# A change to a kernel

A Trainium2 kernel in Tile. Each change is traced through the code before it is run; then its result is given, and at the end why.

## The inputs

From the reference program:

~~~python
D_MODEL = 2048
BATCH = 1
SEQ = 256
DEPTH = 2
DEC_BATCH = 8
DEC_SEQ = 4
PAST_LEN = 2048
PAGE_SIZE = 128
N_MIXERS = 2
N_CONV_LAYERS = (DEPTH + 1) // 2
N_SSM_LAYERS = DEPTH // 2
N_META = 16
D_CONV = D_MODEL
CONV_WIDTH = 3
SSM_GROUP_WIDTH = 16
SSM_GROUPS = D_MODEL // SSM_GROUP_WIDTH
SSM_STATE = 64
D_FF = 4 * D_MODEL
NORM_EPS = 1e-6
kernel_name = "hybrid_shortconv_s5_decoder_step"
~~~

The reference program's inputs, by name, type and shape:

~~~text
x_prompt: float32 [1, 256, 2048]
x_sample: float32 [8, 4, 2048]
state_conv: float32 [1, 8, 2, 2048]
state_ssm_re: float32 [1, 8, 128, 64]
state_ssm_im: float32 [1, 8, 128, 64]
meta_tokens: float32 [16, 2048]
norm_mixer: float32 [2, 2048]
norm_mlp: float32 [2, 2048]
norm_final: float32 [2048]
conv_w_in: float32 [1, 2048, 6144]
conv_w: float32 [1, 3, 2048]
conv_w_out: float32 [1, 2048, 2048]
ssm_lambda_re: float32 [1, 128, 64]
ssm_lambda_im: float32 [1, 128, 64]
ssm_log_step: float32 [1, 128]
ssm_b_re: float32 [1, 128, 64, 16]
ssm_b_im: float32 [1, 128, 64, 16]
ssm_c_re: float32 [1, 128, 16, 64]
ssm_c_im: float32 [1, 128, 16, 64]
ssm_d: float32 [1, 2048]
ssm_glu_w_a: float32 [1, 2048, 2048]
ssm_glu_w_b: float32 [1, 2048, 2048]
mlp_w_up: float32 [2, 2048, 8192]
mlp_w_down: float32 [2, 8192, 2048]
~~~

## The kernel

This version passes the check below. Parts that the changes do not touch are left out, as marked.

~~~python
import math
from contextlib import ExitStack
import concourse.bass as bass
import concourse.tile as tile
from concourse import mybir
from concourse.masks import make_identity
F32 = mybir.dt.float32
F32R = mybir.dt.float32r
I32 = mybir.dt.int32
AF = mybir.ActivationFunctionType
ALU = mybir.AluOpType
PSUM = bass.MemoryType.PSUM
DRAM = bass.MemoryType.DRAM
P = 128
D = 2048
DFF = 8192
NT = D // P
NK = 76
NP = 68
NS = 8
NM = 4
NL = NK - NM
N0 = 4 * NK
N1 = 4 * NL
EPS = 1e-6
LOOK = 2
NRAW = 4
PARTS = (6, 10)
NPHASE1 = 4
class WeightStream:
    def __init__(self, nc, pool, slots):
        self.nc, self.pool, self.slots = nc, pool, slots
        self.raw, self.split = {}, {}
        self.idx = 0
        self.ndma = 0
        self.nprep = 0
    def dma_to(self, n):
        while self.ndma < min(n, len(self.slots)):
            r = self.pool.tile([P, 2, 512], F32, tag="raw", name="raw", bufs=NRAW)
            self.nc.sync.dma_start(out=r, in_=self.slots[self.ndma][0])
            self.raw[self.ndma] = r
            self.ndma += 1
    def prep_to(self, n):
        while self.nprep < min(n, len(self.slots)):
            i = self.nprep
            self.dma_to(i + 1)
            r = self.raw.pop(i)
            hi = self.pool.tile([P, 2, 512], F32R, tag="whi", name="whi", bufs=3)
            lo = self.pool.tile([P, 2, 512], F32R, tag="wlo", name="wlo", bufs=3)
            self.nc.scalar.activation(out=hi, in_=r, func=AF.Copy)
            eng = self.nc.gpsimd if self.slots[i][1] == "pool" else self.nc.vector
            eng.tensor_tensor(out=lo, in0=r, in1=hi.bitcast(F32), op=ALU.subtract)
            self.split[i] = (hi, lo)
            self.nprep += 1
    def take(self):
        i = self.idx
        self.prep_to(i + LOOK + 1)
        self.dma_to(i + LOOK + 1 + NRAW)
        self.idx += 1
        return self.split.pop(i)
def build(ctx, tc, I, O, dbg=None):
    nc = tc.nc
    V, S, G, T = nc.vector, nc.scalar, nc.gpsimd, nc.tensor
    cp = ctx.enter_context(tc.tile_pool(name="cp", bufs=1))
    wp = ctx.enter_context(tc.tile_pool(name="wp", bufs=1))
    rp = ctx.enter_context(tc.tile_pool(name="rp", bufs=1))
    tp = ctx.enter_context(tc.tile_pool(name="tp", bufs=2))
    pp = ctx.enter_context(tc.tile_pool(name="pp", bufs=1, space=PSUM))
    dp = ctx.enter_context(tc.tile_pool(name="dp", bufs=1, space=DRAM))
    ctx.enter_context(tc.manual_schedule())
    def psum():
        return pp.tile([P, 512], F32, tag="ps", name="ps", bufs=7)
    def psum1():
        return pp.tile([P, 512], F32, tag="px", name="px", bufs=1)
    slots = []
    def wslot(w, k0, c0, eng="dve"):
        slots.append((w[k0 * P:(k0 + 2) * P, c0:c0 + 512].rearrange("(t p) c -> p t c", p=P), eng))
    def wgroup(w, kts, c0, eng="dve"):
        for k0 in range(kts[0], kts[-1] + 1, 2):
            wslot(w, k0, c0, eng)
    KALL = list(range(NT))
    K1 = list(range(PARTS[0]))
    K2 = list(range(PARTS[0], NT))
    def wmlp(l):
        up, down = I["mlp_w_up"][l], I["mlp_w_down"][l]
        for f in range(9):
            if f < 8:
                for mg in range(2):
                    wgroup(up, KALL, f * 1024 + mg * 512)
            if f > 0:
                for mg in range(4):
                    wgroup(down, list(range((f - 1) * 8, f * 8)), mg * 512)
# ... lines 93 to 107 left out
    W = WeightStream(nc, wp, slots)
    tasks = []
    bg = []
    heavy = [True]
    def later(fn, delay=1, front=False):
        if front:
            i = 0
            while i < len(tasks) and tasks[i][2]:
                i += 1
            tasks.insert(i, (W.idx + delay, fn, True))
        else:
            tasks.append((W.idx + delay, fn, False))
    pend = []
    def run_pend():
        p = pend[:]
        pend.clear()
        for f in reversed(p):
            f()
    def pop_tasks(n):
        run_pend()
        if tasks and tasks[0][2] and tasks[0][0] <= W.idx:
            tasks.pop(0)[1]()
            if heavy[0]:
                return
        k = 0
        i = 0
        while i < len(tasks) and k < n:
            if not tasks[i][2] and tasks[i][0] <= W.idx:
                tasks.pop(i)[1]()
                k += 1
            else:
                i += 1
    def flush():
        while tasks or pend:
            run_pend()
            if tasks:
                tasks.pop(0)[1]()
    def group(kts, rhs, n, rate=1, fast=False):
        ps = [psum() for _ in range(4)]
        def mm(m, kk, si, hi, lo):
            xh, xl = rhs(kts[si + kk])
            o = ps[m][:, :n]
            wh, wl = hi[:, kk, m * P:(m + 1) * P], lo[:, kk, m * P:(m + 1) * P]
            T.matmul(out=o, lhsT=wh, rhs=xh, start=si == 0 and kk == 0, stop=False)
            T.matmul(out=o, lhsT=wh, rhs=xl, start=False, stop=False)
            T.matmul(out=o, lhsT=wl, rhs=xh, start=False, stop=si + 2 >= len(kts) and kk == 1)
        for si in range(0, len(kts), 2):
            while si == 0 and len(tasks) > 3 and tasks[3][2]:
                tasks.pop(0)[1]()
            hi, lo = W.take()
            if si + 2 >= len(kts):
                order = [(m, kk) for m in range(4) for kk in range(2)]
            else:
                order = [(m, kk) for kk in range(2) for m in range(4 if si else 3)]
                if si == 0:
                    order += [(3, 0), (3, 1)]
            for m, kk in order[:4]:
                mm(m, kk, si, hi, lo)
            pop_tasks(rate)
            for m, kk in order[4:]:
                mm(m, kk, si, hi, lo)
            if len(tasks) > 5 or fast:
                pop_tasks(rate)
            else:
                run_pend()
            if bg:
                f = bg.pop(0)
                if f is not None:
                    f()
        return ps
    ident = cp.tile([P, P], F32, name="ident")
    ones = cp.tile([P, P], F32, name="ones")
    pv = cp.tile([P, P], F32, name="pv")
    a4 = cp.tile([P, 4, 64], F32, name="a4")
    h = cp.tile([P, NT, N0], F32, name="h")
    acc = cp.tile([P, N0], F32, name="acc")
    rstd = cp.tile([P, N0], F32, name="rstd")
    rstd2 = cp.tile([P, N0], F32, name="rstd2")
    one1 = cp.tile([P, 1], F32, name="one1")
    MIX, MLP, FIN, CONV = 0, 32, 64, 80
    def pcol(base, t):
        return pv[:, base + t:base + t + 1]
    V.memset(one1, 1.0)
    V.memset(ones, 1.0)
    make_identity(nc, ident)
    wc = tp.tile([P, 1], F32, tag="warm", name="wc")
    S.activation(out=wc, in_=one1, func=AF.Sqrt)
    xin = rp.tile([P, 2 * 8 * N0], F32, tag="HID", name="xin", bufs=2)
    xin2 = rp.tile([P, 2 * 8 * N0], F32, tag="HID", name="xin2", bufs=2)
    xc = [xin[:, 0:4096].rearrange("p (j c) -> p j c", j=4), xin2[:, 0:4096].rearrange("p (j c) -> p j c", j=4)]
    big = rp.tile([P, 12000], F32, tag="BIG", name="big")
    vyr = rp.tile([P, 2112], F32, tag="VYR", name="vyr")
    past = big[:, 6400:6656].rearrange("p (t r) -> p t r", t=NT)
    ncv = big[:, 6656:6944].rearrange("p (t r) -> p t r", t=NT)
    meta = I["meta_tokens"].rearrange("(k j) d -> k j d", j=4)
    xpr = I["x_prompt"][0].rearrange("(k j) d -> k j d", j=4)
    xsm = I["x_sample"]
    prow = xin[:, 4096:4096 + P]
    prow2 = xin[:, 4096 + P:4096 + 2 * P]
    def load_xp(c, n):
        nc.sync.dma_start(out=xc[c // 1024][NM:NP, :, c % 1024:c % 1024 + n], in_=xpr[:, :, c:c + n])
    load_xp(0, 256)
    nc.sync.dma_start(out=prow[0:32], in_=I["norm_mixer"].rearrange("l (t p) -> (l t) p", p=P))
    W.dma_to(1)
    load_xp(256, 256)
    load_xp(512, 512)
    W.dma_to(2)
    load_xp(1024, 512)
    W.dma_to(3)
    load_xp(1536, 512)
    W.dma_to(NRAW)
    for hf in range(2):
        G.dma_start(out=xc[hf][0:NM], in_=meta[:, :, hf * 1024:hf * 1024 + 1024])
        G.dma_start(out=xc[hf][NP:NK], in_=xsm[:, :, hf * 1024:hf * 1024 + 1024])
    G.dma_start(out=prow2[0:32], in_=I["norm_mlp"].rearrange("l (t p) -> (l t) p", p=P))
    G.dma_start(out=prow2[32:48], in_=I["norm_final"].rearrange("(t p) -> t p", p=P))
    G.dma_start(out=prow2[48:96], in_=I["conv_w"][0].rearrange("w (t p) -> (w t) p", p=P))
    scv = big[:16, 4096:4096 + D]
    for b in range(2):
        G.dma_start(out=scv[b * NS:(b + 1) * NS, :], in_=I["state_conv"][0][:, b, :])
    def cols(ap, n):
        v = ap.rearrange("p (j k) -> p j k", j=4)
        return v[:, :, v.shape[2] - n // 4:]
    def square_acc(t, n, eng=None):
        hv, av = cols(h[:, t, :], n), cols(acc[:, :n], n)
        if t == 0:
            S.activation(out=av, in_=hv, func=AF.Square)
            return
        sq = tp.tile([P, N0], F32, tag="sq", name="sq")
        S.activation(out=cols(sq[:, :n], n), in_=hv, func=AF.Square)
        pend.append(lambda: (eng or V).tensor_tensor(out=acc[:, :n], in0=acc[:, :n], in1=sq[:, :n], op=ALU.add))
    def norm_tile(x, t, n, base, eng=None):
        square_acc(t, n, eng)
        hv = cols(h[:, t, :], n)
        xh, xl = cols(x[:, 0, t, :n], n), cols(x[:, 1, t, :n], n)
        g = pcol(base, t)
        S.activation(out=xh, in_=hv, func=AF.Copy, scale=g)
        pend.append(lambda: V.scalar_tensor_tensor(out=xl, in0=hv, scalar=g, in1=xh.bitcast(F32),
                                                   op0=ALU.mult, op1=ALU.subtract))
    def rsqrt_from(ps, s, y, out, then=None):
        V.tensor_scalar(out=s, in0=ps, scalar1=1.0 / D, scalar2=EPS, op0=ALU.mult, op1=ALU.add)
        S.activation(out=out, in_=s, func=AF.Sqrt)
        def rest():
            V.reciprocal(out=y, in_=out)
            V.tensor_tensor(out=out, in0=y, in1=y, op=ALU.mult)
            V.scalar_tensor_tensor(out=out, in0=out, scalar=-0.5, in1=s, op0=ALU.mult, op1=ALU.mult)
            V.scalar_tensor_tensor(out=out, in0=out, scalar=1.5, in1=y, op0=ALU.add, op1=ALU.mult)
            if then is not None:
                then()
        pend.append(rest)
    def make_rstd(n, then=None):
        ps = psum1()
        T.matmul(out=ps[:, :n], lhsT=ones, rhs=acc[:, :n], start=True, stop=True)
        s = tp.tile([P, N0], F32, tag="sq", name="ns")
        y = tp.tile([P, N0], F32, tag="sq", name="ny")
        rsqrt_from(ps[:, :n], s[:, :n], y[:, :n], rstd[:, :n], then)
    xs = rp.tile([P, 2, NT, N0], F32R, tag="XS", name="xs")
    def params():
        ps = psum1()
        T.transpose(out=ps[:, :32], in_=prow[:32], identity=ident[:32, :32])
        V.tensor_copy(out=pv[:, :32], in_=ps[:, :32])
    def params2():
        ps = psum1()
        T.transpose(out=ps[:, :96], in_=prow2[:96], identity=ident[:96, :96])
        pend.append(lambda: V.tensor_copy(out=pv[:, 32:], in_=ps[:, :96]))
    def load_x(t, ps):
        for j in range(4):
            T.transpose(out=ps[:, j * NK:(j + 1) * NK],
                        in_=xc[t // 8][:NK, j, (t % 8) * P:(t % 8 + 1) * P], identity=ident[:NK, :NK])
        def copy():
            V.tensor_copy(out=h[:, t, :], in_=ps[:, :N0])
            norm_tile(xs, t, N0, MIX, G)
        pend.append(copy)
    for t in range(2):
        load_x(t, psum())
    params()
    run_pend()
    W.prep_to(1)
    for t in range(2, 6):
        load_x(t, psum())
        run_pend()
    W.prep_to(2)
    for t in range(6, 8):
        load_x(t, psum())
        run_pend()
    for t in range(8, NT):
        later(lambda t=t: load_x(t, psum1()), 1)
    later(params2, 7)
    def load_past():
        ps = psum1()
        for t in range(NT):
            T.transpose(out=ps[:, t * 16:(t + 1) * 16], in_=scv[:, t * P:(t + 1) * P], identity=ident[:16, :16])
        pend.append(lambda: V.tensor_copy(out=past, in_=ps[:, :256].rearrange("p (t r) -> p t r", t=NT)))
    def rstd_conv():
        make_rstd(N0, lambda: V.tensor_tensor(out=rstd2, in0=rstd, in1=rstd, op=ALU.mult))
    d_wk = dp.tile([2, 64, P, 64], F32, name="d_wk")
    d_c = dp.tile([2, 64, P, 16], F32, name="d_c")
    d_m1 = dp.tile([NT, 2, 64, 4, 2, 64], F32, name="d_m1")
    d_m2 = dp.tile([NT, 2, 64, 4, 2, 64], F32, name="d_m2")
    d_t = dp.tile([4, 16, P, 4, 16], F32, name="d_t")
    def prep_tasks():
        L = []
        st = {}
        LOG2E = 1.4426950408889634
        LN2H, LN2L = 0.693359375, -2.12194440e-4
        MAGIC = 12582912.0
        TWO_PI_A, TWO_PI_B = 6.28125, 1.9340515136718750e-3
        TWO_PI_C = 2 * math.pi - TWO_PI_A - TWO_PI_B
        EXPC = [1.0 / math.factorial(k) for k in range(9)]
        def nat(i, n=64):
            return st["vy"][:, i * 64:i * 64 + n]
        def t_alloc():
            st["vy"] = rp.tile([P, 2112], F32, tag="VYR", name="nat")
            st["big"] = rp.tile([P, 12000], F32, tag="BIG", name="prep")
            bg_ = st["big"]
            G.dma_start(out=nat(0), in_=I["ssm_lambda_re"][0])
            G.dma_start(out=nat(1), in_=I["ssm_lambda_im"][0])
            G.dma_start(out=nat(2, 1), in_=I["ssm_log_step"].rearrange("o g -> g o"))
            G.dma_start(out=nat(30, 16), in_=I["ssm_d"][0].rearrange("(g c) -> g c", c=16))
            G.dma_start(out=bg_[:, 0:1024], in_=I["ssm_b_re"][0].rearrange("g p c -> g (p c)"))
            G.dma_start(out=bg_[:, 1024:2048], in_=I["ssm_b_im"][0].rearrange("g p c -> g (p c)"))
        L.append(t_alloc)
        L += [None] * 3
        def vexp(x, out, ta, tb, tcc):
            V.tensor_scalar(out=ta, in0=x, scalar1=-87.0, scalar2=88.0, op0=ALU.max, op1=ALU.min)
            V.tensor_scalar(out=tb, in0=ta, scalar1=LOG2E, scalar2=MAGIC, op0=ALU.mult, op1=ALU.add)
            V.tensor_scalar(out=tb, in0=tb, scalar1=-MAGIC, scalar2=None, op0=ALU.add)
            V.scalar_tensor_tensor(out=ta, in0=tb, scalar=-LN2H, in1=ta, op0=ALU.mult, op1=ALU.add)
            V.scalar_tensor_tensor(out=ta, in0=tb, scalar=-LN2L, in1=ta, op0=ALU.mult, op1=ALU.add)
            V.tensor_scalar(out=tcc, in0=ta, scalar1=EXPC[8], scalar2=None, op0=ALU.mult)
            for k in range(7, 0, -1):
                V.scalar_tensor_tensor(out=tcc, in0=tcc, scalar=EXPC[k], in1=ta, op0=ALU.add, op1=ALU.mult)
            V.tensor_scalar(out=tcc, in0=tcc, scalar1=1.0, scalar2=None, op0=ALU.add)
            V.tensor_scalar(out=tb.bitcast(I32), in0=tb, scalar1=127.0, scalar2=8388608.0, op0=ALU.add, op1=ALU.mult)
            V.tensor_tensor(out=out, in0=tcc, in1=tb, op=ALU.mult)
        def t_exp():
            vexp(nat(2, 1), nat(3, 1), nat(4, 1), nat(5, 1), nat(6, 1))
            V.tensor_scalar(out=nat(7), in0=nat(0), scalar1=nat(3, 1), scalar2=None, op0=ALU.mult)
            vexp(nat(7), nat(24), nat(4), nat(5), nat(6))
        def t_trig():
# ... lines 348 to 354 left out
            V.tensor_scalar(out=r, in0=r, scalar1=-3.1415925, scalar2=3.1415925, op0=ALU.max, op1=ALU.min)
            S.activation(out=nat(25), in_=r, func=AF.Sin)
            V.scalar_tensor_tensor(out=n_, in0=r, scalar=-1.0, in1=r, op0=ALU.mult, op1=ALU.max)
            V.tensor_scalar(out=n_, in0=n_, scalar1=-1.0, scalar2=math.pi / 2, op0=ALU.mult, op1=ALU.add)
            S.activation(out=nat(26), in_=n_, func=AF.Sin)
        def cmul(o, a, b):
            t = nat(4)
            G.tensor_tensor(out=nat(o), in0=nat(a), in1=nat(b), op=ALU.mult)
            G.tensor_tensor(out=t, in0=nat(a + 1), in1=nat(b + 1), op=ALU.mult)
            G.tensor_tensor(out=nat(o), in0=nat(o), in1=t, op=ALU.subtract)
            G.tensor_tensor(out=nat(o + 1), in0=nat(a), in1=nat(b + 1), op=ALU.mult)
            G.tensor_tensor(out=t, in0=nat(a + 1), in1=nat(b), op=ALU.mult)
            G.tensor_tensor(out=nat(o + 1), in0=nat(o + 1), in1=t, op=ALU.add)
        def t_abar():
# ... lines 369 to 381 left out
            V.tensor_tensor(out=nat(7), in0=nr, in1=li, op=ALU.mult)
            V.tensor_tensor(out=nat(6), in0=nat(6), in1=nat(7), op=ALU.subtract)
            V.tensor_tensor(out=nat(17), in0=nat(6), in1=nat(27), op=ALU.mult)
        def t_pow():
            cmul(10, 8, 8)
            cmul(12, 10, 8)
            cmul(14, 10, 10)
            for n in range(1, 4):
                cmul(16 + 2 * n, 14 + 2 * n, 8)
        def t_a4():
            ps = psum1()
            for ri in range(2):
                T.transpose(out=ps[:64, ri * P:(ri + 1) * P], in_=nat(14 + ri), identity=ident)
            T.transpose(out=ps[:16, 256:256 + P], in_=nat(30, 16), identity=ident)
            V.tensor_copy(out=nat(28, P)[:16], in_=ps[:16, 256:256 + P])
            for g2 in range(2):
                sl = slice(g2 * 64, g2 * 64 + 64)
                re = ps[:64, 0:P].rearrange("p (q g) -> p q g", g=2)[:, :, g2]
                im = ps[:64, P:2 * P].rearrange("p (q g) -> p q g", g=2)[:, :, g2]
# ... lines 401 to 405 left out
        def t_w(ri, tau):
            bg_ = st["big"]
            b = [bg_[:, x * 1024:(x + 1) * 1024].rearrange("g (p c) -> g p c", c=16) for x in range(2)]
            tmp = bg_[:, 2048:3072].rearrange("g (p c) -> g p c", c=16)
            wb = bg_[:, 3072:7168].rearrange("g (p t c) -> g p t c", t=4, c=16)
            e = [nat(16 + 2 * tau + x).unsqueeze(2).to_broadcast([P, 64, 16]) for x in range(2)]
            o = wb[:, :, tau, :]
            G.tensor_tensor(out=o, in0=b[ri], in1=e[0], op=ALU.mult)
            G.tensor_tensor(out=tmp, in0=b[1 - ri], in1=e[1], op=ALU.mult)
            G.tensor_tensor(out=o, in0=o, in1=tmp, op=ALU.subtract if ri == 0 else ALU.add)
        def t_wm(ri, tau):
            bg_ = st["big"]
            wb = bg_[:, 3072:7168].rearrange("g (p t c) -> g p t c", t=4, c=16)
            mb = bg_[:, 7168:11264].rearrange("g (j c p) -> g j c p", j=4, c=16)
            S.activation(out=mb[:, 3 - tau], in_=wb[:, :, tau, :].rearrange("g p c -> g c p"), func=AF.Copy)
        def t_wout(ri):
            bg_ = st["big"]
            G.dma_start(out=d_wk[ri].rearrange("p g x -> g p x"),
                        in_=bg_[:, 3072:7168].rearrange("g (p x) -> g p x", p=64))
        def t_m1out(ri, a):
            for g in (2 * a, 2 * a + 1):
                G.dma_start(out=d_m1[:, g % 2, :, g // 2, ri, :],
                            in_=st["big"][g::8, 7168:11264].rearrange("t (x p) -> t x p", p=64))
        for ri in range(2):
            for tau in range(4):
                L.append(lambda ri=ri, tau=tau: t_w(ri, tau))
                L += [None, None]
            L += [None]
            for tau in range(4):
                L.append(lambda ri=ri, tau=tau: t_wm(ri, tau))
            L += [None, lambda ri=ri: t_wout(ri)]
            L += [lambda ri=ri, a=a: t_m1out(ri, a) for a in range(4)]
            L += [None] * 6
        def t_cload():
            bg_ = st["big"] = rp.tile([P, 12000], F32, tag="BIG", name="prep2")
            G.dma_start(out=bg_[:, 0:1024], in_=I["ssm_c_re"][0].rearrange("g c p -> g (c p)"))
            G.dma_start(out=bg_[:, 1024:2048], in_=I["ssm_c_im"][0].rearrange("g c p -> g (c p)"))
        def t_cneg():
            bg_ = st["big"]
            G.tensor_scalar(out=bg_[:, 1024:2048], in0=bg_[:, 1024:2048], scalar1=-1.0, scalar2=None, op0=ALU.mult)
        L.extend([t_cload, None, None, None, t_cneg])
        def cbuf(ri, hf):
            off = 4096 + ((ri * 2 + hf) % 2) * 2560
            return st["big"][:, off:off + 2560].rearrange("g (p i c) -> g p i c", p=32, i=5)
        def t_m2(ri, hf, i):
            bg_ = st["big"]
            ps_ = slice(hf * 32, hf * 32 + 32)
            c = [bg_[:, x * 1024:(x + 1) * 1024].rearrange("g (c p) -> g p c", c=16)[:, ps_, :] for x in range(2)]
            o = cbuf(ri, hf)[:, :, i, :]
            if i == 0:
                G.tensor_copy(out=o, in_=c[ri])
                return
            tmp = bg_[:, 2048:2560].rearrange("g (p c) -> g p c", c=16)
            a = [nat(8 + 2 * (i - 1) + x)[:, ps_].unsqueeze(2).to_broadcast([P, 32, 16]) for x in range(2)]
            G.tensor_tensor(out=o, in0=c[ri], in1=a[0], op=ALU.mult)
            G.tensor_tensor(out=tmp, in0=c[1 - ri], in1=a[1], op=ALU.mult)
            G.tensor_tensor(out=o, in0=o, in1=tmp, op=ALU.add if ri == 0 else ALU.subtract)
        def t_m2out(ri, hf, a):
            cb = cbuf(ri, hf)
            ps_ = slice(hf * 32, hf * 32 + 32)
            if a == 0:
                G.dma_start(out=d_c[ri].rearrange("p g x -> g p x")[:, ps_, :], in_=cb[:, :, 0, :])
            for g in (2 * a, 2 * a + 1):
                G.dma_start(out=d_m2[:, g % 2, ps_, g // 2, ri, :],
                            in_=cb[g::8, :, 1:5, :].rearrange("t p i c -> t p (i c)"))
        for ri in range(2):
            for hf in range(2):
                for i in range(5):
                    L.append(lambda ri=ri, hf=hf, i=i: t_m2(ri, hf, i))
                    L.append(None)
                for a in range(4):
                    L.append(lambda ri=ri, hf=hf, a=a: t_m2out(ri, hf, a))
        L += [None] * 4
        def t_kalloc():
            st["big"] = rp.tile([P, 12000], F32, tag="BIG", name="prep3")
            G.memset(st["big"][:, 7168:11264], 0.0)
            G.dma_start(out=d_t.rearrange("j c (a g) i e -> (j c a) (g i e)", a=2), in_=st["big"][:, 7168:11264])
        def kld(c):
            off = (c % 2) * 2560
            b = st["big"]
            return (b[:, off:off + 2048].rearrange("r (g x) -> r g x", g=32),
                    b[:, off + 2048:off + 2560].rearrange("r (g x) -> r g x", g=32))
        def t_kload(c):
            wl, cl = kld(c)
            gs = slice(c * 32, c * 32 + 32)
            G.dma_start(out=wl, in_=d_wk.rearrange("r p g x -> (r p) g x")[:, gs, :])
            G.dma_start(out=cl, in_=d_c.rearrange("r p g x -> (r p) g x")[:, gs, :])
        def ks():
            return st["big"][:64, 5120:7168].rearrange("r (g e) -> r g e", e=16)
        def t_kmm(c, part):
            wl, cl = kld(c)
            if part == 0:
                st["kps"] = psum1()
            ps = st["kps"]
            for g in range(part * 8, part * 8 + 8):
                T.matmul(out=ps[:64, g * 16:(g + 1) * 16], lhsT=wl[:, g, :], rhs=cl[:, g, :], start=True, stop=True)
            if part == 3:
                S.activation(out=ks()[:, c * 32:(c + 1) * 32, :], in_=ps[:64, :512].rearrange("r (g e) -> r g e", e=16),
                             func=AF.Copy)
        def t_d():
            tmp = st["big"][:16, 0:2048].rearrange("r (g e) -> r g e", e=16)
            G.tensor_tensor(out=tmp, in0=ident[:16, :16].unsqueeze(1).to_broadcast([16, P, 16]),
                            in1=nat(28, P)[:16].unsqueeze(2).to_broadcast([16, P, 16]), op=ALU.mult)
            G.tensor_tensor(out=ks()[:16], in0=ks()[:16], in1=tmp, op=ALU.add)
        def t_tout(tau, j):
            G.dma_start(out=d_t[j, :, :, j + tau, :], in_=ks()[tau * 16:(tau + 1) * 16])
        L.append(t_kalloc)
        L += [lambda: t_kload(0), lambda: t_kload(1)]
        L += [None] * 12
        for c in range(4):
            for part in range(4):
                L.append(lambda c=c, part=part: t_kmm(c, part))
            if c < 2:
                L.append(lambda c=c: t_kload(c + 2))
            L += [None] * 8
        L += [t_d, None]
        for tau in range(4):
            for j in range(4 - tau):
                L += [lambda tau=tau, j=j: t_tout(tau, j), None]
        return L
    ct = [big[:, i * 304:(i + 1) * 304] for i in range(4)]
    vx = [big[:, 1216 + i * 456:1216 + (i + 1) * 456].rearrange("p (b k) -> p b k", b=6) for i in range(4)]
    z = [None, None]
    def rhs_of(x):
        return lambda kt: (x[:, 0, kt, :], x[:, 1, kt, :])
    def rhs_hid(b):
        return lambda kt: (b[kt // 8][:, 0, kt % 8, :], b[kt // 8][:, 1, kt % 8, :])
    def split(src, dh, dl):
        S.activation(out=dh, in_=src, func=AF.Copy)
        pend.append(lambda: V.tensor_tensor(out=dl, in0=src, in1=dh.bitcast(F32), op=ALU.subtract))
    def ev_c(i, ps):
        V.tensor_tensor(out=ct[i], in0=ps[:, :N0], in1=rstd2, op=ALU.mult)
    def ev_h(t, i, ps):
        v = vx[i]
        V.tensor_tensor(out=v[:, 2:6, :].rearrange("p b k -> p (b k)"), in0=ps[:, :N0], in1=ct[i], op=ALU.mult)
        G.tensor_copy(out=v[:, 0:2, 1:NP], in_=v[:, 4:6, 0:NP - 1])
        G.memset(v[:, 0:2, 0:1], 0.0)
        G.tensor_copy(out=v[:, 0:2, NP:NK], in_=past[:, t, :].rearrange("p (b s) -> p b s", b=2))
        G.tensor_copy(out=ncv[:, t, :].rearrange("p (b k) -> p b k", b=2), in_=v[:, 4:6, NP - 1:NK])
    def ev_b(t, i, ps):
        v = vx[i].rearrange("p b k -> p (b k)")
        c1 = tp.tile([P, N0], F32, tag="ea", name="c1")
        S.activation(out=c1, in_=v[:, 0:N0], func=AF.Copy, scale=pcol(CONV, t))
        b = tp.tile([P, N0], F32, tag="eb", name="b")
        V.tensor_tensor(out=b, in0=ps[:, :N0], in1=rstd, op=ALU.mult)
        V.scalar_tensor_tensor(out=c1, in0=v[:, NK:NK + N0], scalar=pcol(CONV + 16, t), in1=c1,
                               op0=ALU.mult, op1=ALU.add)
        V.scalar_tensor_tensor(out=c1, in0=v[:, 2 * NK:2 * NK + N0], scalar=pcol(CONV + 32, t), in1=c1,
                               op0=ALU.mult, op1=ALU.add)
        V.tensor_tensor(out=c1, in0=b, in1=c1, op=ALU.mult)
        zt = z[t // 8]
        split(c1, zt[:, 0, t % 8, :], zt[:, 1, t % 8, :])
    for mg in range(4):
        for part in range(3):
            if mg == 0 and part == 0:
                later(rstd_conv, 7)
            ps = group(KALL, rhs_of(xs), N0, fast=mg == 0 and part == 0)
            if mg % 2 == 0 and part == 2:
                z[mg // 2] = rp.tile([P, 2, 8, N0], F32R, tag="HID", name="z", bufs=2)
            for i in range(4):
                t = mg * 4 + i
                if part == 0:
                    later(lambda i=i, p=ps[i]: ev_c(i, p), front=True)
                    if mg == 0 and i == 3:
                        later(load_past)
                elif part == 1:
                    later(lambda t=t, i=i, p=ps[i]: ev_h(t, i, p), front=True)
                else:
                    later(lambda t=t, i=i, p=ps[i]: ev_b(t, i, p), front=True)
    def h_add(t, ps, n):
        hv = cols(h[:, t, :], n)
        V.tensor_tensor(out=hv, in0=hv, in1=cols(ps[:, :n], n), op=ALU.add)
    cvt = [None]
    def conv_state_out(c):
        if c == 0:
            cvt[0] = rp.tile([P, 2112], F32, tag="VYR", name="cvt")
        cv = cvt[0]
        ps = psum1()
        for t in range(4):
            T.transpose(out=ps[:18, t * P:(t + 1) * P], in_=ncv[:, c * 4 + t, :], identity=ident)
        def ev():
            S.activation(out=cv[:18, c * 512:(c + 1) * 512], in_=ps[:18, :512], func=AF.Copy)
            if c == 3:
                for b in range(2):
                    G.dma_start(out=O[2][0, 0, b:b + 1, :], in_=cv[b * 9:b * 9 + 1, :D])
                    G.dma_start(out=O[5][0, :, b, :], in_=cv[b * 9 + 1:b * 9 + 9, :D])
        pend.append(ev)
    xs_mlp = rp.tile([P, 2, NT, N0], F32R, tag="XS", name="xs_m0")
    def ev_out(x, t, ps, n, base):
        h_add(t, ps, n)
        norm_tile(x, t, n, base)
    for mg in range(4):
        ps = group(KALL, rhs_hid(z), N0)
        for i in range(4):
            later(lambda t=mg * 4 + i, p=ps[i]: ev_out(xs_mlp, t, p, N0, MLP), front=True)
        if mg == 0:
            for c in range(4):
                later(lambda c=c: conv_state_out(c))
        if mg == 2:
            bg.extend(prep_tasks())
    if dbg and dbg.get("stage") == 1:
        flush()
        nc.sync.dma_start(out=dbg["h"], in_=h)
        return
    def ev_up(hb, i, ps, n):
        zt = tp.tile([P, N0], F32, tag="ea", name="zt")
        V.tensor_tensor(out=zt[:, :n], in0=ps[:, :n], in1=rstd[:, :n], op=ALU.mult)
        at = tp.tile([P, N0], F32, tag="eb", name="at")
        V.scalar_tensor_tensor(out=at[:, :n], in0=zt[:, :n], scalar=0.0, in1=zt[:, :n], op0=ALU.max, op1=ALU.mult)
        split(at[:, :n], hb[:, 0, i, :n], hb[:, 1, i, :n])
    def mlp(x, n, base, last_ev):
        later(lambda: make_rstd(n), 5)
        hb = [None] * 8
        for f in range(9):
            if f < 8:
                hb[f] = rp.tile([P, 2, 8, N0], F32R, tag="HID", name="hid", bufs=2)
                for mg in range(2):
                    ps = group(KALL, lambda kt: (x()[:, 0, kt, :n], x()[:, 1, kt, :n]), n)
                    for i in range(4):
                        later(lambda b=hb[f], k=mg * 4 + i, p=ps[i]: ev_up(b, k, p, n), front=True)
            if f > 0:
                b = hb[f - 1]
                for mg in range(4):
                    ps = group(range(8), lambda kt: (b[:, 0, kt, :n], b[:, 1, kt, :n]), n)
                    for i in range(4):
                        t = mg * 4 + i
                        later(lambda t=t, p=ps[i]: h_add(t, p, n), front=True)
                    if f == 8:
                        for i in range(4):
# ... lines 635 to 637 left out
    SPLIT = 12
    def ssm_alloc():
        xr = ssm["xr"] = rp.tile([P, 2 * NT * N0], F32, tag="XS", name="ssm_xr")
        ssm["U"] = xr[:, 0:64 * NK].rearrange("p (q k) -> p q k", q=64)
        vy = rp.tile([P, 2112], F32, tag="VYR", name="vy")
        ssm["vy"] = [vy[:NK, i * 512:(i + 1) * 512] for i in range(4)]
        ssm["nvy"] = 0
        b = rp.tile([P, 12000], F32, tag="BIG", name="ssm_big")
# ... lines 646 to 666 left out
        tb = rp.tile([P, 2 * 8 * N0], F32, tag="HID", name="ssm_tb", bufs=2)
# ... lines 668 to 676 left out
    def ssm_h0(ri):
        ps = psum1()
        for a in range(4):
            T.transpose(out=ps[:, a * P:(a + 1) * P], in_=ssm["h0"][:, ri, a, :], identity=ident)
        pv_ = ps[:, :512].rearrange("p (s q) -> p s q", s=NS)
        for pi in range(2):
            q0 = 0 if pi == 0 else PARTS[0] * 4
            V.tensor_copy(out=ssm["SH"][pi][:, NP:NK, ri, :], in_=pv_[:, :, q0:q0 + PARTS[pi] * 4])
    def vy_next():
        v = ssm["vy"][ssm["nvy"] % 4]
        ssm["nvy"] += 1
        return v
    def st_a(t, psum=psum):
        x1 = tp.tile([P, N0], F32, tag="ea", name="x1")
        if t < SPLIT:
            S.activation(out=x1, in_=h[:, t, :], func=AF.Copy, scale=pcol(MIX + 16, t))
        else:
            G.tensor_scalar(out=x1, in0=h[:, t, :], scalar1=pcol(MIX + 16, t), scalar2=None, op0=ALU.mult)
        ps = psum()
        for j in range(4):
            T.transpose(out=ps[:NK, j * P:(j + 1) * P], in_=x1[:, j * NK:(j + 1) * NK], identity=ident)
# ... lines 698 to 701 left out
        if t % 2 and t < SPLIT:
            pend.append(lambda: V.tensor_copy(out=dst, in_=src))
        else:
            pend.append(lambda: S.activation(out=dst, in_=src, func=AF.Copy))
    def st_b(t, psum=psum):
        v = ssm.pop(("v", t))
        ps = psum()
        for q in range(4):
            T.transpose(out=ps[:, q * NK:(q + 1) * NK], in_=v[:, q * P:(q + 1) * P], identity=ident[:NK, :NK])
        dst = ssm["U"][:, t * 4:t * 4 + 4, :]
        src = ps[:, :N0].rearrange("p (q k) -> p q k", q=4)
        if t % 2:
            pend.append(lambda: S.activation(out=dst, in_=src, func=AF.Copy))
        else:
            pend.append(lambda: V.tensor_copy(out=dst, in_=src))
    HALF = (slice(0, 64), slice(64, 128))
    def load_m1(t):
        for g2, g in enumerate(HALF):
            nc.sync.dma_start(out=ssm["m1"][t % 5][g, :, g], in_=d_m1[t, g2].rearrange("x q r p -> x (q r) p"))
    def load_m2(t):
        for g2, g in enumerate(HALF):
            nc.sync.dma_start(out=ssm["m2"][t % 2][g, :, g], in_=d_m2[t, g2].rearrange("x q r p -> x (q r) p"))
    def load_t(t):
        for g2, g in enumerate(HALF):
            nc.sync.dma_start(out=ssm["tt"][t % 6][g, :, g],
                              in_=d_t.rearrange("j c g i e -> (j c) g (i e)")[:, t * 8 + g2:t * 8 + 8:2, :])
    def part_of(t):
        return (0, t) if t < PARTS[0] else (1, t - PARTS[0])
    def st_m1(t):
        m = ssm["m1"][t % 5]
        pi, tl = part_of(t)
        sh = ssm["SH"][pi]
        for qq in range(2):
            ps = psum()
            for n in range(4):
                T.matmul(out=ps[:, n * NK:(n + 1) * NK], lhsT=m[:, qq * 4 + n, :],
                         rhs=ssm["U"][:, t * 4 + qq * 2 + n // 2, :], start=True, stop=True)
            pr = ps[:, :N0].rearrange("p (q r k) -> p q r k", q=2, r=2)
            q0 = tl * 4 + qq * 2
            d1 = sh[:, 1:NP, :, q0:q0 + 2].rearrange("p s r q -> p q r s")
            d2 = sh[:, NK:85, :, q0:q0 + 2].rearrange("p s r q -> p q r s")
            if pi == 0 and qq == 1:
                V.tensor_copy(out=d1, in_=pr[:, :, :, 0:NP - 1])
                V.tensor_copy(out=d2, in_=pr[:, :, :, NP - 1:NK])
            else:
                S.activation(out=d1, in_=pr[:, :, :, 0:NP - 1], func=AF.Copy)
                S.activation(out=d2, in_=pr[:, :, :, NP - 1:NK], func=AF.Copy)
        if t + 5 < NT:
            load_m1(t + 5)
    def powers(n):
        pr, pi_ = ssm["pw"]
        t1 = ssm["st"][0][:, 0:64]
        for o, x, y, op in ((pr, pr, pi_, ALU.subtract), (pi_, pi_, pr, ALU.add)):
            G.tensor_tensor(out=o[:, n, :], in0=x[:, n - 1, :], in1=pr[:, 0, :], op=ALU.mult)
            G.tensor_tensor(out=t1, in0=y[:, n - 1, :], in1=pi_[:, 0, :], op=ALU.mult)
            G.tensor_tensor(out=o[:, n, :], in0=o[:, n, :], in1=t1, op=op)
    def qrange(pi):
        q0 = 0 if pi == 0 else PARTS[0] * 4
        return q0, PARTS[pi] * 4
    NBK, LBK = 4, 17
    def st_scan(pi):
        sh = ssm["SH"][pi]
        q0, nq = qrange(pi)
        bv = sh[:, 0:NP].rearrange("p (b s) r q -> p b s r q", b=NBK)
        cnt = [0]
        def tmp(nb):
            i = cnt[0] % 6
            cnt[0] += 1
            return tmp2[:, i * 320:i * 320 + nb * 2 * nq].rearrange("p (b r q) -> p b r q", b=nb, r=2)
        def coef(k, nb):
            return a4[:, 2 * k:2 * k + 2, q0:q0 + nq].unsqueeze(1).to_broadcast([P, nb, 2, nq])
        def step(items):
            us = []
            for prev, dst, nb in items:
                u, tr = tmp(nb), tmp(nb)
                V.tensor_tensor(out=u, in0=coef(1, nb), in1=prev[:, :, ::-1, :], op=ALU.mult)
                V.tensor_tensor(out=tr, in0=coef(0, nb), in1=prev, op=ALU.mult)
                us.append((u, tr, dst))
            for u, tr, dst in us:
                V.tensor_tensor(out=dst, in0=dst, in1=u, op=ALU.add)
            for u, tr, dst in us:
                V.tensor_tensor(out=dst, in0=dst, in1=tr, op=ALU.add)
# ... lines 784 to 787 left out
        def carry(c, dst):
            t = tmp2[:, 1280:1280 + 4 * nq].rearrange("p (a q) -> p a q", a=4)
            e, f = pr[:, LBK - 1], pi_[:, LBK - 1]
            V.tensor_tensor(out=t[:, 0], in0=f, in1=c[:, 1], op=ALU.mult)
            V.tensor_tensor(out=t[:, 1], in0=f, in1=c[:, 0], op=ALU.mult)
            V.tensor_tensor(out=t[:, 2], in0=e, in1=c[:, 0], op=ALU.mult)
            V.tensor_tensor(out=t[:, 3], in0=e, in1=c[:, 1], op=ALU.mult)
            V.tensor_tensor(out=dst[:, 0], in0=dst[:, 0], in1=t[:, 0], op=ALU.subtract)
            V.tensor_tensor(out=dst[:, 1], in0=dst[:, 1], in1=t[:, 1], op=ALU.add)
            V.tensor_tensor(out=dst, in0=dst, in1=t[:, 2:4], op=ALU.add)
# ... lines 798 to 804 left out
        for b in range(1, NBK):
# ... lines 806 to 812 left out
            V.tensor_tensor(out=hi_, in0=hi_, in1=t3, op=ALU.add)
            V.tensor_tensor(out=hr, in0=hr, in1=t2, op=ALU.subtract)
            V.tensor_tensor(out=hi_, in0=hi_, in1=t1, op=ALU.add)
    def st_scan_samples(pi):
        sh = ssm["SH"][pi]
        q0, nq = qrange(pi)
        x, y = (s_[:, 0:NS * nq].rearrange("p (s q) -> p s q", s=NS) for s_ in ssm["st"])
        dst, src = sh[:, NK + 1:NK + 1 + NS], sh[:, NP:NK]
        ar, ai = (a4[:, k, q0:q0 + nq].unsqueeze(1).to_broadcast([P, NS, nq]) for k in (0, 3))
        for ri in range(2):
            d = dst[:, :, ri]
            G.tensor_tensor(out=x, in0=ar, in1=src[:, :, ri], op=ALU.mult)
            G.tensor_tensor(out=y, in0=ai, in1=src[:, :, 1 - ri], op=ALU.mult)
            G.tensor_tensor(out=x, in0=x, in1=y, op=ALU.subtract if ri == 0 else ALU.add)
            G.tensor_tensor(out=d, in0=d, in1=x, op=ALU.add)
    def st_t(t):
        ps = ssm[("y", t)] = psum()
        for ql in range(4):
            T.matmul(out=ps[:NK, ql * P:(ql + 1) * P], lhsT=ssm["U"][:, t * 4 + ql, :], rhs=ssm["tt"][t % 6][:, ql, :],
                     start=ql == 0, stop=False)
        if t + 6 < NT:
            load_t(t + 6)
    def st_y(t):
        pi, tl = part_of(t)
        ps = ssm.pop(("y", t))
        for n in range(8):
            T.matmul(out=ps[:NK, n // 2 * P:(n // 2 + 1) * P], lhsT=ssm["SH"][pi][:, 0:NK, n % 2, tl * 4 + n // 2],
                     rhs=ssm["m2"][t % 2][:, n, :], start=False, stop=n == 7)
        if t + 2 < NT:
            load_m2(t + 2)
        y = ssm[("yt", t)] = vy_next()
        S.activation(out=y.rearrange("k (i g c) -> k g i c", i=4, g=8),
                     in_=ps[:NK, :512].rearrange("k (g i c) -> k g i c", g=8, i=4), func=AF.Copy)
    def g_at(t):
        p0 = PARTS[0]
        if t < p0:
            return gh[0][:, t, :], gh[0][:, p0 + t, :]
        n = NT - 2 * p0
        hi = gh[1][:, t - p0, :]
        return hi, (gh[0][:, p0 + t, :] if t < p0 + n else gh[1][:, t, :])
    def st_c(t):
        y = ssm.pop(("yt", t)).rearrange("k (i x) -> k i x", i=4)
        ps = psum()
        for i in range(4):
            T.transpose(out=ps[:, i * NK:(i + 1) * NK], in_=y[:, i, :],
                        identity=ident[:NK, :NK])
        gt = tp.tile([P, N0], F32, tag="eb", name="gt")
        S.activation(out=gt[:, :N1].rearrange("p (i k) -> p i k", i=4),
                     in_=ps[:, :N0].rearrange("p (i k) -> p i k", i=4)[:, :, NM:], func=AF.Gelu_apprx_tanh)
        gt_hi, gt_lo = g_at(t)
        S.activation(out=gt_hi, in_=gt[:, :N1], func=AF.Copy)
        G.tensor_tensor(out=gt_lo, in0=gt[:, :N1], in1=gt_hi.bitcast(F32), op=ALU.subtract)
    def warm_sqrt():
        w = tp.tile([P, 1], F32, tag="warm", name="warm")
        S.activation(out=w, in_=one1, func=AF.Sqrt)
    alloc_done = [False]
    def ssm_pre(t):
        def sa():
            if not alloc_done[0]:
                ssm_alloc()
                later(lambda: ssm_h0(0), 3)
                later(lambda: ssm_h0(1), 4)
                for n in range(1, LBK):
                    powers(n)
                alloc_done[0] = True
            square_acc(t, N0)
            if t < SPLIT:
                st_a(t, psum1)
            if t == 11:
                warm_sqrt()
        if t < SPLIT:
            later(sa, 1)
            later(lambda: st_b(t, psum1), 2)
        else:
            later(sa, 1)
    heavy[0] = False
    mlp(lambda: xs_mlp, N0, MLP, ssm_pre)
    assert not bg
    flush()
    if dbg and dbg.get("stage") == 2:
        nc.sync.dma_start(out=dbg["h"], in_=h)
        return
    for t in range(SPLIT, NT):
        st_a(t)
        if t == SPLIT + 1:
            run_pend()
    ps = psum()
    accv = acc.rearrange("p (j k) -> p j k", j=4)
    for j in range(4):
        T.matmul(out=ps[:, :NK], lhsT=ssm["sel"][:, j, :], rhs=accv[:, j, :], start=j == 0, stop=j == 3)
    rT = rstd2[:, :NK]
    rsqrt_from(ps[:, :NK], rstd2[:, NK:2 * NK], rstd2[:, 2 * NK:3 * NK], rT)
    run_pend()
    for t in range(SPLIT, NT):
        st_b(t)
    run_pend()
    tmp2 = ssm["tmp"]
    gh[0] = rp.tile([P, NT, N1], F32R, tag="HID", name="g0", bufs=2)
    def scale_u(t):
        u = ssm["U"][:, t * 4:t * 4 + 4, :]
        V.tensor_tensor(out=u, in0=u, in1=rT.unsqueeze(1).to_broadcast([P, 4, NK]), op=ALU.mult)
# ... lines 914 to 930 left out
    for t in range(5):
        st_t(t)
    def y_run(ts):
        ts = list(ts)
        for n, t in enumerate(ts):
            if ("y", t) not in ssm:
                st_t(t)
            st_y(t)
            if n > 0:
                st_c(ts[n - 1])
        st_c(ts[-1])
    y_run(TP1)
    part = ssm["part"]
    fin = ssm["fin"]
    def fin_copy(pi):
        q0, nq = qrange(pi)
        G.tensor_copy(out=fin[0].rearrange("p (s r q) -> p s r q", s=9, r=2)[:, :, :, q0:q0 + nq],
                      in_=ssm["SH"][pi][:, NK:85])
    fin_copy(0)
    def rhs_g(kt):
        return g_at(kt)
    for gi in range(NPHASE1):
        ps = group(K1, rhs_g, N1, 0)
# ... lines 954 to 956 left out
    gh[1] = rp.tile([P, NT, N1], F32R, tag="HID", name="g1", bufs=2)
    y_run(TP2)
    def fin_tr(a):
        ps = psum1()
        n = 4 if a < 2 else 1
        for s in range(n):
            T.transpose(out=ps[:, s * P:(s + 1) * P], in_=fin[0][:, (a * 4 + s) * P:(a * 4 + s + 1) * P], identity=ident)
        S.activation(out=fin[1][:, a * 512:a * 512 + n * P], in_=ps[:, :n * P], func=AF.Copy)
        if a == 2:
            fv = fin[1].rearrange("r (s x) -> r s x", s=9)
            for ri in range(2):
                rows = slice(ri * 64, ri * 64 + 64)
                G.dma_start(out=O[3 + ri][0, 0].rearrange("(q g) p -> q (g p)", g=2), in_=fv[rows, 0, :])
                G.dma_start(out=O[6 + ri][0].rearrange("s (q g) p -> q s (g p)", g=2), in_=fv[rows, 1:9, :])
    fin_copy(1)
    for a in range(3):
        later(lambda a=a: fin_tr(a), 4 + a)
    xs_l1 = [None]
    held = []
    def ev_gb(mg, i, ps, pt):
        sg = ssm["sg"][(mg % 2) * 4 + i]
        src = ps[:, :N1]
        if pt is not None:
            V.tensor_tensor(out=pt, in0=pt, in1=src, op=ALU.add)
            src = pt
        S.activation(out=sg, in_=src, func=AF.Sigmoid)
    def ev_ga(mg, i, ps, pt):
        t = mg * 4 + i
        sg = ssm["sg"][(mg % 2) * 4 + i]
        src = ps[:, :N1]
        if pt is not None:
            V.tensor_tensor(out=pt, in0=pt, in1=src, op=ALU.add)
            src = pt
        V.tensor_tensor(out=sg, in0=sg, in1=src, op=ALU.mult)
        hv = cols(h[:, t, :], N1)
        V.tensor_tensor(out=hv, in0=hv, in1=cols(sg, N1), op=ALU.add)
        (held if hold[0] else tasks).append((W.idx, lambda: norm_l1(t), False))
    def norm_l1(t):
        if xs_l1[0] is None:
            xs_l1[0] = rp.tile([P, 2, NT, N0], F32R, tag="XS", name="xs_m1")
        norm_tile(xs_l1[0], t, N1, MLP + 16)
# ... lines 998 to 1002 left out
        ps = group(K2 if gi < NPHASE1 else KALL, rhs_g, N1)
# ... lines 1004 to 1010 left out
    def fin_ev(t):
        def fe():
            if "xf" not in fb:
                fb["xf"] = rp.tile([P, 2 * NT * N0], F32, tag="XS", name="xf")
                fb["out"] = rp.tile([P, 12000], F32, tag="BIG", name="yout")
            square_acc(t, N1)
            S.activation(out=cols(fb["xf"][:, t * N1:(t + 1) * N1], N1), in_=cols(h[:, t, :], N1), func=AF.Copy,
                         scale=pcol(FIN, t))
        later(fe)
# ... lines 1020 to 1026 left out
        T.matmul(out=psr[:NL, j:j + 1], lhsT=accv[:, j, :], rhs=one1, start=True, stop=True)
# ... lines 1028 to 1043 left out
        cs = slice(mg * 512, mg * 512 + 512)
        nc.sync.dma_start(out=yp[:, :, cs], in_=ov[0:64, :, cs])
        S.dma_start(out=O[1][:, :, cs], in_=ov[64:72, :, cs])
_INS = ["x_prompt", "x_sample", "state_conv", "state_ssm_re", "state_ssm_im", "meta_tokens",
# ... lines 1048 to 1050 left out
_OUTS = [(1, 256, D), (8, 4, D), (1, 1, 2, D), (1, 1, 128, 64), (1, 1, 128, 64),
         (1, 8, 2, D), (1, 8, 128, 64), (1, 8, 128, 64)]
def kernel(**inputs):
# ... lines 1054 to 1058 left out
    for n in _INS:
        a = np.ascontiguousarray(inputs[n])
        arrays[f"in_{n}"] = a
        ins[n] = nc.dram_tensor(f"in_{n}", a.shape, mybir.dt.from_np(a.dtype), kind="ExternalInput").ap()
    for i, s in enumerate(_OUTS):
        outs.append(nc.dram_tensor(f"out_{i}", s, F32, kind="ExternalOutput").ap())
# ... lines 1065 to 1069 left out
~~~

## The check

Each version is built for the chip and then run in the instruction-level simulator with its race detector on. The run must end, and the outputs must be finite and agree with the reference within bounds. A version can fail by a data race, a semaphore race, a deadlock, NaN or inf, wrong values, a read of memory that it has not written, or a refusal by the build. The simulator fills memory that was never written with NaN and refuses most reads of bytes that still belong to an earlier tile. Tile gives a tile its slot at its first write; tiles of one tag take their slots in the order in which the code first writes them, while other ready work may be reordered; a deadlock over slots is found when the kernel is built. The race detector takes semaphore waits and drains, with what follows from them, as order. Queue order serves between TensorE's matmuls and transposes, except in the row-tile case below; on another engine it does not order a compute instruction's write after an earlier compute instruction's read, whatever the distance. It also counts as data races, when nothing orders them, two engines on one PSUM bank and 32-partition quadrant, reads included; two matmuls from different row tiles of one tiling mode into one bank and quadrant; and two Pool instructions in which different Q7 cores both read or both write the same 16 partitions, the cores being counted from each operand's start partition. A wait on an engine's compute instruction covers its earlier compute instructions. Most reads of SBUF or PSUM bytes last written under another tensor's name are refused, padding included.

## Change 1, to the kernel above

~~~diff
--- before.py
+++ after.py
@@ -190,6 +190,10 @@
     V.memset(one1, 1.0)
     V.memset(ones, 1.0)
     make_identity(nc, ident)
+    G.memset(acc, 0.0)
+    wps = psum1()
+    for _ in range(4):
+        T.matmul(out=wps[:, :P], lhsT=ones, rhs=ones, start=True, stop=True)
     wc = tp.tile([P, 1], F32, tag="warm", name="wc")
     S.activation(out=wc, in_=one1, func=AF.Sqrt)
     xin = rp.tile([P, 2 * 8 * N0], F32, tag="HID", name="xin", bufs=2)
@@ -207,6 +211,8 @@
     def load_xp(c, n):
         nc.sync.dma_start(out=xc[c // 1024][NM:NP, :, c % 1024:c % 1024 + n], in_=xpr[:, :, c:c + n])
     load_xp(0, 256)
+    S.dma_start(out=xc[0][0:NM, :, 0:256], in_=meta[:, :, 0:256])
+    S.dma_start(out=xc[0][NP:NK, :, 0:256], in_=xsm[:, :, 0:256])
     nc.sync.dma_start(out=prow[0:32], in_=I["norm_mixer"].rearrange("l (t p) -> (l t) p", p=P))
     W.dma_to(1)
     load_xp(256, 256)
@@ -217,8 +223,10 @@
     load_xp(1536, 512)
     W.dma_to(NRAW)
     for hf in range(2):
-        G.dma_start(out=xc[hf][0:NM], in_=meta[:, :, hf * 1024:hf * 1024 + 1024])
-        G.dma_start(out=xc[hf][NP:NK], in_=xsm[:, :, hf * 1024:hf * 1024 + 1024])
+        c0 = 256 if hf == 0 else 0
+        cs = slice(hf * 1024 + c0, hf * 1024 + 1024)
+        G.dma_start(out=xc[hf][0:NM, :, c0:], in_=meta[:, :, cs])
+        G.dma_start(out=xc[hf][NP:NK, :, c0:], in_=xsm[:, :, cs])
     G.dma_start(out=prow2[0:32], in_=I["norm_mlp"].rearrange("l (t p) -> (l t) p", p=P))
     G.dma_start(out=prow2[32:48], in_=I["norm_final"].rearrange("(t p) -> t p", p=P))
     G.dma_start(out=prow2[48:96], in_=I["conv_w"][0].rearrange("w (t p) -> (w t) p", p=P))
@@ -228,22 +236,23 @@
     def cols(ap, n):
         v = ap.rearrange("p (j k) -> p j k", j=4)
         return v[:, :, v.shape[2] - n // 4:]
-    def square_acc(t, n, eng=None):
+    def square_acc(t, n, eng=None, first=None):
         hv, av = cols(h[:, t, :], n), cols(acc[:, :n], n)
-        if t == 0:
+        if t == 0 if first is None else first:
             S.activation(out=av, in_=hv, func=AF.Square)
             return
         sq = tp.tile([P, N0], F32, tag="sq", name="sq")
         S.activation(out=cols(sq[:, :n], n), in_=hv, func=AF.Square)
         pend.append(lambda: (eng or V).tensor_tensor(out=acc[:, :n], in0=acc[:, :n], in1=sq[:, :n], op=ALU.add))
+    def scale_hi(x, t, n, base):
+        S.activation(out=cols(x[:, 0, t, :n], n), in_=cols(h[:, t, :], n), func=AF.Copy, scale=pcol(base, t))
+    def scale_lo(x, t, n, base):
+        V.scalar_tensor_tensor(out=cols(x[:, 1, t, :n], n), in0=cols(h[:, t, :], n), scalar=pcol(base, t),
+                               in1=cols(x[:, 0, t, :n], n).bitcast(F32), op0=ALU.mult, op1=ALU.subtract)
     def norm_tile(x, t, n, base, eng=None):
         square_acc(t, n, eng)
-        hv = cols(h[:, t, :], n)
-        xh, xl = cols(x[:, 0, t, :n], n), cols(x[:, 1, t, :n], n)
-        g = pcol(base, t)
-        S.activation(out=xh, in_=hv, func=AF.Copy, scale=g)
-        pend.append(lambda: V.scalar_tensor_tensor(out=xl, in0=hv, scalar=g, in1=xh.bitcast(F32),
-                                                   op0=ALU.mult, op1=ALU.subtract))
+        scale_hi(x, t, n, base)
+        pend.append(lambda: scale_lo(x, t, n, base))
     def rsqrt_from(ps, s, y, out, then=None):
         V.tensor_scalar(out=s, in0=ps, scalar1=1.0 / D, scalar2=EPS, op0=ALU.mult, op1=ALU.add)
         S.activation(out=out, in_=s, func=AF.Sqrt)
@@ -274,25 +283,40 @@
         for j in range(4):
             T.transpose(out=ps[:, j * NK:(j + 1) * NK],
                         in_=xc[t // 8][:NK, j, (t % 8) * P:(t % 8 + 1) * P], identity=ident[:NK, :NK])
-        def copy():
-            V.tensor_copy(out=h[:, t, :], in_=ps[:, :N0])
-            norm_tile(xs, t, N0, MIX, G)
-        pend.append(copy)
-    for t in range(2):
-        load_x(t, psum())
+        return ps
+    def load_cp(t, ps):
+        V.tensor_copy(out=h[:, t, :], in_=ps[:, :N0])
+        scale_hi(xs, t, N0, MIX)
+    def load_tile(t):
+        ps = load_x(t, psum1())
+        def cp():
+            load_cp(t, ps)
+            square_acc(t, N0, G, False)
+            pend.append(lambda: scale_lo(xs, t, N0, MIX))
+        pend.append(cp)
+    p8 = [load_x(0, psum())]
     params()
-    run_pend()
-    W.prep_to(1)
-    for t in range(2, 6):
-        load_x(t, psum())
-        run_pend()
+    load_cp(0, p8[0])
+    for t in range(1, 4):
+        p8.append(load_x(t, psum()))
+        load_cp(t, p8[t])
+        if t == 1:
+            W.prep_to(1)
+        scale_lo(xs, t - 1, N0, MIX)
+    scale_lo(xs, 3, N0, MIX)
     W.prep_to(2)
-    for t in range(6, 8):
-        load_x(t, psum())
-        run_pend()
+    for t in range(4, 8):
+        p8.append(load_x(t, psum()))
+    load_cp(4, p8[4])
+    def lo_of(*ts):
+        pend.append(lambda: [scale_lo(xs, t, N0, MIX) for t in ts])
+    later(lambda: (load_cp(5, p8[5]), lo_of(4, 5)))
+    later(lambda: (load_cp(6, p8[6]), load_cp(7, p8[7]), lo_of(6, 7)))
     for t in range(8, NT):
-        later(lambda t=t: load_x(t, psum1()), 1)
-    later(params2, 7)
+        later(lambda t=t: load_tile(t))
+    for t in range(0, 8, 2):
+        later(lambda t=t: (square_acc(t, N0, G, False), square_acc(t + 1, N0, G, False)))
+    later(params2)
     def load_past():
         ps = psum1()
         for t in range(NT):
~~~

### Trace

1. The hunks in diff order.
   - Preamble: `G.memset(acc, 0.0)`, and four matmuls of `ones` by `ones` into `wps` (tag `px`, one buffer, 128 columns).
   - Loads: the first 256 columns of `meta` and `xsm` move to `S.dma_start`. The `G.dma_start` pair for `hf == 0` starts at column 256.
   - `square_acc` gains `first`. `norm_tile` is divided into `scale_hi` and `scale_lo`.
   - Opening tiles: `load_x` returns its bank. Tiles 0 to 7 take eight `ps` tiles (7 buffers) in `p8`. Copies of tiles 5, 6 and 7 become tasks, and tiles 8 to 15 become `load_tile` tasks.
   - Squares of tiles 0 to 7 become four tasks of two `square_acc` calls each (tag `sq`, two buffers from `tp`). `params2` loses its delay of 7.

2. Preamble. `ones` is written by `V.memset` before the matmuls read it. `wps` is [128, 512] fp32, one bank, and 128 columns are written with `start=True, stop=True`. Nothing reads it, so its only accessors are these matmuls, and the next `px` tile, in `params`, follows them. `acc` is an SBUF tile, legal for Pool. It is fully written before any add reads it, which `first=False` needs. Closed.

3. Loads. For `hf = 0`, `c0 = 256` and `cs = slice(256, 1024)`, so destination `[0:4, :, 256:1024]` and source are both 4 x 4 x 768. For `hf = 1`, the range is 1024 to 2048 into the whole 1024 columns. The Scalar loads cover 0 to 256 for rows 0:4 and 68:76, and `load_xp` covers rows 4:68. Every byte of `xc` that the transposes read has one writer. Closed.

4. Can eight `ps` tiles plus a group fit seven banks? `p8[0]` to `p8[6]` take seven banks and `p8[7]` needs one more. `load_cp(0)` to `load_cp(3)` are issued before `p8[7]` is written, so four banks come back. The first group then needs four: one of the eight tiles is over the seven, and `p8[1]`, `p8[2]`, `p8[3]` and `p8[4]` are released by copies already issued. Held are `p8[5..7]`, and 3 + 4 = 7. Closed.

5. Does `xs` get written before the group reads it? Before the group, hi and lo of tiles 0 to 3 and hi of tile 4 exist. `scale_hi` for tile 0 reads `pv`, which `params()` fills by a direct `V.tensor_copy`. All task entries are due at `W.idx` 1. The first group has `fast=True`, so each of its eight steps calls `pop_tasks(1)` twice, each call running `run_pend()` and then one task.
   - si=0: tiles 0, 1 read. Pops: copy 5; then lo 4, 5 and copies 6, 7.
   - si=2: tiles 2, 3 read. Pops: lo 6, 7 and `load_tile(8)`; then `cp` of 8 and `load_tile(9)`.
   - si=4: tiles 10, 11 loaded. si=6: tiles 12, 13. si=8: tiles 14, 15.
   - Tile t's lo part comes one pop after its `cp`; tile 9, for instance, has both by the second pop of si=4, before si=8 reads it. Tile 15 is finished in si=10, before si=14.
   No read precedes its write in the code. Closed.

6. Is `px` freed between `load_tile` calls? At each pop, `run_pend` issues `load_cp(t, ps)` for the previous tile before the next `load_x(t, psum1())`. One buffer suffices.

7. Does tag `sq` have enough buffers? `sq = tp.tile([P, N0], F32, tag="sq", name="sq")` in a pool with `bufs=2`. The square is written at once; its reader is the add in `pend`. `run_pend` copies and clears the list, then runs `for f in reversed(p)`, so closures appended meanwhile wait for the next call.
   - Middle trip, the pop that runs `cp` of tile 9: the list is add8, lo8, `cp9`. Reversed: `cp9` writes sq9 while sq8 lives, then lo8, then add8. Two live, two buffers: it fits. sq10 takes sq8's buffer after add8.
   - Trips to tile 15 repeat this pattern.

8. The transition at si=10, first pop. The list is add14, lo14, `cp15`. Reversed: `cp15` writes sq15 into the buffer freed by add13 and appends add15 and lo15; then lo14; then add14, which frees sq14. `pend` is now add15, lo15. The same pop then runs the first pair task: `(square_acc(0, N0, G, False), square_acc(1, N0, G, False))`.
   - sq0 takes sq14's buffer.
   - sq1 finds both buffers held, by sq15 (reader add15) and sq0 (reader add0). Both readers are still in `pend`, later in the code.
   - `pend` becomes add15, lo15, add0, add1.

9. Could add15 simply run ahead on Pool and free the buffer? The next `run_pend` reverses the list: add1, add0, lo15, add15. Each add is `in0=acc ... out=acc` over the same 304 columns, so trace order makes add0 depend on add1 and add15 depend on add0. add1 reads sq1. The chain is:
   - Scalar's write of sq1 waits for a buffer, hence for add15 or add0;
   - add15 waits for add0's `acc`, and add0 waits for add1's;
   - add1 waits for sq1.
   This is a cycle whichever buffer is waited for, and reordering independent work does not remove it. The old code put one square per pop, so never more than two were live. The finding is a slot deadlock, certain on every schedule.

10. Remaining places. Later pairs (2, 3), (4, 5), (6, 7) start after `run_pend` has issued the earlier adds, so both buffers are free. `params2` and `rstd_conv` run at si=14, with adds 6 and 7 issued by the first pop's `run_pend` and the `pv` copy before `make_rstd`, so ordering there would be sound. `scale_lo` uses the same operand kinds as the removed closure. The left-out parts do not bear on `sq` in this first group.

11. Weighing. The loads, banks and `xs` order close. The fault found is in tag `sq`: the first pair of deferred squares meets tile 15's pending add, and the reversed list puts that add behind the one needing the missing buffer. The slot allocation is worked out when the kernel is built, so this would be met before any value is computed. The forecast is a deadlock.

Verdict before the run: it deadlocks (chance of passing: 4 in 100).

### Result

The version deadlocked.

~~~text
DeadlockException: Deadlock detected!
Tile sq_471 (needed by I-472, InstActivation from kernel.py::245) is waiting for a slot of tag 'sq' (without tag= or offset=, a tile's tag is its name) of pool 'tp' (bufs=2); all of that tag's slots are held by sq_465, sq_469.
Tile raw_497 (needed by I-498, InstDMACopy from kernel.py::40) is waiting for a slot of tag 'raw' (without tag= or offset=, a tile's tag is its name) of pool 'wp' (bufs=4); all of that tag's slots are held by raw_293, raw_345, raw_397, raw_449.
If the tiles on a line above must be live at the same time, raise bufs= for their tag or give some of them another tag.
  line 1089, in kernel: with tile.TileContext(nc) as tc, ExitStack() as ctx:
~~~

## Trying a fix

Steps 8 and 9 found it: sq_471 is tile 1's square; sq_465 and sq_469, tiles 15 and 0, fill tag `sq` (bufs=2). Pending adds must be issued between the pair's squares. Separately, `rstd_conv` now takes pop 16, leaving `rest` pending when `ev_c(0)` reads `rstd2`.

~~~diff
--- before.py
+++ after.py
@@ -316,5 +316,5 @@
         later(lambda t=t: load_tile(t))
     for t in range(0, 8, 2):
-        later(lambda t=t: (square_acc(t, N0, G, False), square_acc(t + 1, N0, G, False)))
+        later(lambda t=t: (square_acc(t, N0, G, False), run_pend(), square_acc(t + 1, N0, G, False)))
     later(params2)
     def load_past():
@@ -585,4 +585,6 @@
                 later(rstd_conv, 7)
             ps = group(KALL, rhs_of(xs), N0, fast=mg == 0 and part == 0)
+            if mg == 0 and part == 0:
+                run_pend()
             if mg % 2 == 0 and part == 2:
                 z[mg // 2] = rp.tile([P, 2, 8, N0], F32R, tag="HID", name="z", bufs=2)
~~~

Within a pair, `run_pend()` issues add0, lo15 and add15 before sq1 is written, so two buffers serve. Sixteen tasks fill sixteen pops; the call after the first group writes `rstd2` before the next group's `while` runs `ev_c(0)`. Eight single-square tasks would instead push `rstd_conv` past that group. No tile or space is added. The remaining risk is an unrelated fault in the opening loads or left-out lines. Chance of passing: 88 in 100.

The patched version passed the check.

The run confirms that the patched version builds and passes, though it was not run on a chip. The first hunk cures the deadlock and gives up deferring each pair's first add to the next pop. "must be issued between the pair's squares" is too strong: a `run_pend()` before the pair's first square would issue add15 and leave both buffers for the pair. The second hunk rests on the code; no run tested it alone.

## Why change 1 failed

A tile's slot in tag `sq` comes back only after its reader, and program order here is the order in which `run_pend` issues the closures, reversed. Adds that share `acc` cannot overtake one another. The message gives the slot rule; the code gives the order. In the kernel before the change, each pop of the first group made at most one square, so the same reversed list was safe.

On a chip. The build stops while the instructions are being ordered, so no program exists and nothing reaches a chip.

The trace in hindsight. The forecast was right, by the right cause. Steps 7 to 9 decided it, and their live squares, reversed list and two holders recount correctly.

Step 5 is false in "All task entries are due at `W.idx` 1": `later(rstd_conv, 7)` is called with `W.idx` 0, so it is due at 7. The deadlock does not depend on it, since that task is last and runs in the second pop of si=14.

Step 10 is false in "so ordering there would be sound": it follows `rstd_conv` to `make_rstd` but not to its deferred `rest`, which writes `rstd2`. By the code, nothing in the failing version runs `rest` before the next group's first `ev_c`. No run showed this, because the build stopped at the deadlock.

That reordering could not free a buffer rests on the chain in step 9. The checks of loads, banks and `xs` order are borne out by the patched version, which keeps those lines. No step in the finding rested on left-out lines.

To carry over. When a change can leave more tiles of a tag waiting for readers in a deferred list than the tag has buffers, replay that list in its real order, reversed here. Check that no older tile's release depends, through a shared accumulator or otherwise, on the read of the tile still lacking a buffer. When it adds tasks, also check that the last one's deferred part still runs before its readers.
